# A change to a kernel

A Trainium2 kernel in raw Bass. Each change is traced through the code before it is run; then its result is given, and at the end why.

## The inputs

From the reference program:

~~~python
D_MODEL = 1024
BATCH = 1
SEQ = 256
DEPTH = 2
CHUNK = 64
Q_BLOCK = 128
HEAD_DIM = 64
A_HEADS = 8
A_KV_HEADS = 2
A_WINDOW = 128
A_WINDOW_CHUNKS = A_WINDOW // CHUNK
B_HEADS = 8
FORGET_BIAS_INIT = 2.0
C_HEADS = D_MODEL // (2 * HEAD_DIM)
A_Q = A_HEADS * HEAD_DIM
A_KV = A_KV_HEADS * HEAD_DIM
B_W = B_HEADS * HEAD_DIM
EVEN_IN = A_Q + 2 * A_KV + 3 * B_W + B_HEADS
EVEN_MIX = A_Q + B_W
C_QK = 2 * C_HEADS * HEAD_DIM
C_V = C_HEADS * 2 * HEAD_DIM
ODD_IN = 2 * C_QK + C_V
D_FF = 2816
N_EXPERTS = 8
TOP_K = 2
D_FF_EXPERT = 3584
MOE_BLOCK = 256
N_EVEN = (DEPTH + 1) // 2
N_ODD = DEPTH // 2
ALPHA = (2.0 * DEPTH) ** 0.25
BETA = (8.0 * DEPTH) ** -0.25
LN_EPS = 1e-5
RMS_EPS = 1e-5
NEG_INF = -1e30
kernel_name = "hybrid_swa_fox_diffattn_moe_deepnorm"
_drawn_inputs = setup_inputs
def setup_inputs(seed: int = 0) -> dict:
    key = jax.random.key(seed)
    ks = iter(jax.random.split(key, 32))
    def nrm(shape, scale):
        return scale * jax.random.normal(next(ks), shape, jnp.float32)
    D = D_MODEL
    return {
        "x": nrm((BATCH, SEQ, D), 1.0),
        "e_w_in": nrm((N_EVEN, D, EVEN_IN), D ** -0.5),
        "e_b_forget": FORGET_BIAS_INIT + nrm((N_EVEN, B_HEADS), 0.1),
        "e_sinks": nrm((N_EVEN, A_HEADS), 0.5),
        "e_w_out": nrm((N_EVEN, EVEN_MIX, D), BETA * EVEN_MIX ** -0.5),
        "e_ln1_g": 1.0 + nrm((N_EVEN, D), 0.02),
        "e_ln1_b": nrm((N_EVEN, D), 0.02),
        "e_w_gate": nrm((N_EVEN, D, D_FF), D ** -0.5),
        "e_w_up": nrm((N_EVEN, D, D_FF), D ** -0.5),
        "e_w_down": nrm((N_EVEN, D_FF, D), BETA * D_FF ** -0.5),
        "e_ln2_g": 1.0 + nrm((N_EVEN, D), 0.02),
        "e_ln2_b": nrm((N_EVEN, D), 0.02),
        "o_w_in": nrm((N_ODD, D, ODD_IN), D ** -0.5),
        "o_lambda_q1": nrm((N_ODD, HEAD_DIM), 0.1),
        "o_lambda_k1": nrm((N_ODD, HEAD_DIM), 0.1),
        "o_lambda_q2": nrm((N_ODD, HEAD_DIM), 0.1),
        "o_lambda_k2": nrm((N_ODD, HEAD_DIM), 0.1),
        "o_subln_g": 1.0 + nrm((N_ODD, 2 * HEAD_DIM), 0.02),
        "o_w_out": nrm((N_ODD, C_V, D), BETA * C_V ** -0.5),
        "o_ln1_g": 1.0 + nrm((N_ODD, D), 0.02),
        "o_ln1_b": nrm((N_ODD, D), 0.02),
        "o_w_router": nrm((N_ODD, D, N_EXPERTS), D ** -0.5),
        "o_w_gate": nrm((N_ODD, N_EXPERTS, D, D_FF_EXPERT), D ** -0.5),
        "o_w_up": nrm((N_ODD, N_EXPERTS, D, D_FF_EXPERT), D ** -0.5),
        "o_w_down": nrm((N_ODD, N_EXPERTS, D_FF_EXPERT, D), BETA * D_FF_EXPERT ** -0.5),
        "o_ln2_g": 1.0 + nrm((N_ODD, D), 0.02),
        "o_ln2_b": nrm((N_ODD, D), 0.02),
    }
def setup_inputs(seed=0):
    import zlib
    import numpy as np
    out = dict(_drawn_inputs(seed))
    spreads = {}
    factors = {'e_b_forget': 64.0,
     'e_sinks': 8.0,
     'o_lambda_q1': 3.264,
     'o_lambda_k1': 5.007,
     'o_lambda_q2': 3.233,
     'o_lambda_k2': 4.407,
     'o_subln_g': 7.521,
     'o_ln2_g': 7.793,
     'o_ln2_b': 7.844}
    for name, (base, spread) in spreads.items():
        noise = np.random.default_rng([zlib.crc32(name.encode()), seed]).standard_normal(out[name].shape)
        drawn = base * np.exp(spread * noise) if base else spread * noise
        out[name] = __import__('jax').numpy.asarray(drawn.astype(out[name].dtype))
    for name, factor in factors.items():
        out[name] = (out[name] * factor).astype(out[name].dtype)
    return out
~~~

## The kernel

This version passes the check below. Parts that the changes do not touch are left out, as marked.

~~~python
from contextlib import ExitStack
import numpy as np
import concourse.bass as bass
from concourse import mybir
ALU = mybir.AluOpType
ACT = mybir.ActivationFunctionType
AX_X = mybir.AxisListType.X
F32 = mybir.dt.float32
F32R = mybir.dt.float32r
I32 = mybir.dt.int32
P = 128
D = 1024
TOK = 256
TB = TOK // P
KT = D // P
CHUNK = 64
DH = 64
HEADS = 8
A_Q, A_KV, B_W = 512, 128, 512
D_FF = 2816
N_EXP = 8
D_FFE = 3584
ALPHA = 4.0 ** 0.25
EPS = 1e-5
LAMBDA_INIT = 0.8 - 0.6 * float(np.exp(-0.3))
BIG = 3.0e38
UNIT = 2048
FC = D_FF // 256
EC = D_FFE // 512
U_IN_E, U_OUT, U_FFN, U_IN_O = 10, 4, 3 * FC, 12
K_OUT_E = U_IN_E
K_FFN = K_OUT_E + U_OUT
K_IN_O = K_FFN + U_FFN
K_OUT_O = K_IN_O + U_IN_O
N_DENSE = K_OUT_O + U_OUT
PER_EXP = 6 * EC
SPLIT_AHEAD = 3
N_MOE = N_EXP * PER_EXP
N_PASS1 = N_MOE + SPLIT_AHEAD
DENSE_SLOTS = 7
SLOTS = 14
assert N_DENSE % DENSE_SLOTS == 0 and PER_EXP % SLOTS == 0
assert N_DENSE % SPLIT_AHEAD == 0 and PER_EXP % SPLIT_AHEAD == 0
FFN_ORDER = []
# ... lines 45 to 47 left out
EXP_ORDER = []
# ... lines 49 to 53 left out
C_ID, C_TRI, C_QS, C_IOTA, C_REV, C_TOK, C_ROW, C_END = 0, 128, 384, 388, 516, 524, 526, 534
BIAS_W = 384
B_A, B_B, B_C, B_END = 0, 384, 768, 1152
GROUPS = [("A", 0, 0), ("A", 1, 0), ("B", 0, 0), ("B", 1, 0),
          ("C", 0, 0), ("C", 1, 0), ("C", 0, 1), ("C", 1, 1)]
TR_BEFORE = [0]
for _kind, _qblk, _map in GROUPS:
    TR_BEFORE.append(TR_BEFORE[-1] + (2 * (_qblk + 1) if _kind != "C" or _map == 1 else 0))
WARM_START, WARM_FIRST, WARM_NORM = 9, 7, 12
WARM_ROUTE = (8, 4, 3, 8)
def hidden_after(what, c):
    if what == "up" and c in (0, FC - 1):
        return c
    if what == "down" and c + 1 < FC - 1:
        return c + 1
    return None
def slope(h):
    return 2.0 ** (-(h + 1))
def dense_slot(k):
    if k < N_DENSE:
        return k % DENSE_SLOTS, k // DENSE_SLOTS + 1
    return moe_slot(k - N_DENSE)
def moe_slot(m):
    s = (m + DENSE_SLOTS) % SLOTS
    return s, (N_DENSE // DENSE_SLOTS if s < DENSE_SLOTS else 0) + m // SLOTS + 1
LAST_SLOT = moe_slot(N_MOE - SLOTS)[0]
TAIL_BANKS = (7, 4, 0, 2)
PICK_AT = (26, 29, 32, 35)
ROWS_AT = (0, 2, 4, 6, 8, 10, 12)
def trunk(nc, x_in, w_dense, w_moe, cst, bias_cst, vec_rows, sinks, b_forget, lam_rows, subln, w_router, out):
    with ExitStack() as ctx:
        def sb(name, shape, dt=F32):
            return ctx.enter_context(nc.sbuf_tensor(name, shape, dt))
        def sem(name):
            return ctx.enter_context(nc.semaphore(name))
        raw = sb("raw", [P, SLOTS * UNIT])
        whi = sb("whi", [P, SPLIT_AHEAD, UNIT], F32R)
        wlo = sb("wlo", [P, SPLIT_AHEAD, UNIT], F32R)
        x = sb("x", [P, TB, D])
        acc = sb("acc", [P, TB, D])
        xt = sb("xt", [P, KT, 2, TOK], F32R)
# ... lines 95 to 120 left out
        cum_rows = nc.dram_tensor("cum_rows", (8, TOK), F32, kind="Internal").ap()
        pick_row = mx[:, 0, 0:2 * TB].bitcast(I32)
        pick_gate = rec[:, 0, 0:2 * TB]
        y_rows = nc.dram_tensor("y_rows", (N_EXP * P, D), F32, kind="Internal").ap()
        x_slots = nc.dram_tensor("x_slots", (N_EXP * P, D), F32, kind="Internal").ap()
        x_to = sb("x_to", [P, 2 * TB], I32)
        x_rows = nc.dram_tensor("x_rows", (TOK, D), F32, kind="Internal").ap()
# ... lines 128 to 137 left out
        S = [extra[:, 6144 + 2048 * i:8192 + 2048 * i].rearrange("p (h n) -> p h n", h=8) for i in range(2)]
# ... lines 139 to 141 left out
        PT = 2 * PT2 + [None, None, PT2[0], PT2[1]]
        PROB = 2 * S + [S[0], extra[:, 12288:14336].rearrange("p (h n) -> p h n", h=8), S[1], S[1]]
        def hidden(c):
            if c < FC - 1:
                return [t[:, :].rearrange("p (k n) -> p k n", k=2) for t in (hth, htl)]
            return xth[:, 0:2, :], xtl[:, 0:2, :]
# ... lines 148 to 162 left out
        def out_half(t, nn):
            return t[:, 4 - 4 * nn:8 - 4 * nn, P:TOK]
        def expert_hidden(c, f):
            if c < EC - 1:
                return hth[:, f * P:(f + 1) * P], htl[:, f * P:(f + 1) * P]
            return xth[:, f, P:TOK], xtl[:, f, P:TOK]
        def expert_hidden_all(c):
            if c < EC - 1:
                return [t[:, :].rearrange("p (k n) -> p k n", k=4) for t in (hth, htl)]
            return [t[:, 0:4, P:TOK] for t in (xth, xtl)]
        def part_bank(q):
            return ps[(2, 3, 0, 1)[q]]
        def out_bank(nn):
            return ps[5 + nn][:, :].rearrange("p (k n) -> p k n", k=4)
# ... lines 177 to 183 left out
        ps = [ctx.enter_context(nc.psum_tensor(f"ps{i}", [P, 512], F32)) for i in range(8)]
# ... lines 185 to 223 left out
        added = sem("norm_input_ready")
# ... lines 225 to 228 left out
        sum_rdy = sem("branch_sum_ready")
# ... lines 230 to 281 left out
        OUT_BANKS = [(0,), (1,), (2,), (3,), None, None, (0, 1), (2, 3)]
        def prob_banks(g):
            return (0, 1) if g == 3 else (6, 7)
        def tile_of(t, i):
            if t == 1:
                return i % 2, i // 2, (6, 7, 0, 1)[i]
            if t == 5:
                return i // 2, i % 2, i % 2
            return i // 2, i % 2, i
        BETWEEN = [{4: [("scores", 0, 4)], 5: [("turn", 0, 0), ("scores", 1, 0)],
# ... lines 292 to 296 left out
        def heads_in_psum(qblk):
            return [ps[OUT_BANKS[6 + qblk][h // 4]][:, (h % 4) * P:(h % 4) * P + P] for h in range(8)]
        VALUE_ORDER = (0, 1, 2, 3, 6, 7)
        SCORE_ORDER = (0, 2, 1, 3, 4, 6, 5, 7)
        def score_at(h):
            return ps[2 * (h % 2) + h // 4], (h // 2 % 2) * 256
        def unit(t, j):
            return t[:, j % SPLIT_AHEAD, :]
        def as_cols(t, j):
            return unit(t, j).rearrange("p (k n) -> p k n", k=KT)
        def as_rows(t, j):
            return unit(t, j).rearrange("p (k n) -> p k n", k=2)
        def as_half(t, j):
            return unit(t, j).rearrange("p (k n) -> p k n", k=4)
        def yb(tb, n):
            return ps[4 + 2 * tb + n]
# ... lines 313 to 315 left out
            def load(src, s):
                sp.dma_start(raw[:, s * UNIT:(s + 1) * UNIT], src).then_inc(loaded[s], 16)
# ... lines 318 to 348 left out
            def store(n):
                for tb in range(TB):
                    for c, done, before in ((slice(0, 512), x_half, 6), (slice(512, D), src_rdy, 8)):
                        sp.wait_ge(done, before + 2 * n + tb + 1)
                        sp.dma_start(out[0, tb * P:(tb + 1) * P, c], xo[:, tb, c]).then_inc(stored, 16)
# ... lines 354 to 393 left out
            def gather_rows(n):
                pool.wait_ge(ix_rdy, n - (N_EXP - 1))
                pool.wait_ge(ga_ps, n)
                pool.indirect_dma_start(out=xg, out_offset=None, in_=x_rows[:, :],
                                        in_offset=bass.IndirectOffsetOnAxis(ap=slot_tok[:, 0:1], axis=0),
                                        bounds_check=TOK - 1, oob_is_err=False).then_inc(ga_in, 16)
# ... lines 400 to 430 left out
            with pool.Else():
                pool.nop()
        @block.tensor
        def _(pe):
            mm = pe.matmul
            def three(o, lh, ll, rh, rl, start, stop):
                mm(o, lh, rh, start=start, stop=False)
                mm(o, lh, rl, start=False, stop=False)
                return mm(o, ll, rh, start=False, stop=stop)
            def keep_warm(n, bank, tile=ident):
                for _ in range(n):
                    mm(ps[bank][:, 0:P], tile, tile, start=True, stop=True)
            def turn(t, tiles=range(4), wait=True):
                src = acc if t in (1, 4) else x
                for j in tiles:
                    if j == 2 and t in (2, 3, 5):
                        keep_warm(WARM_NORM, 3)
                    tb, half, bank = tile_of(t, j)
                    if t == 0:
                        pe.wait_ge(x_here[tb], 16)
                        pe.wait_ge(c_in, 16)
                    elif t == 1:
                        pe.wait_ge(o_ev, 2 * half + tb + 1)
                    elif t == 4 or half == 1:
                        pe.wait_ge(src_rdy, 2 * (t - 2) + tb + 1)
                    else:
                        pe.wait_ge(x_half, 2 * (t - 2) + tb + 1)
                    for i in range(4):
                        kt = 4 * half + i
                        r = pe.transpose(ps[bank][:, i * P:(i + 1) * P], src[:, tb, kt * P:(kt + 1) * P], ident)
                    r.then_inc(xt_ps, 1)
                if wait:
                    turned(t, tiles[-1])
            def turned(t, i):
                pe.wait_ge(xth_rdy, 4 * t + i + 1)
                pe.wait_ge(xtl_rdy, 4 * t + i + 1)
            def to_rows(k, bank, t=None):
                h, l = as_cols(whi, k), as_cols(wlo, k)
                for b in range(2):
                    for kt in range(KT):
                        if t and (b, kt) == (0, 4):
                            turned(t, 3)
                        c = slice(b * P, b * P + P)
                        r = three(ps[bank][:, b * TOK:(b + 1) * TOK], h[:, kt, c], l[:, kt, c],
                                  xth[:, kt, :], xtl[:, kt, :], kt == 0, kt == KT - 1)
                return r
            def to_rows_wide(k, bank, t=None):
                h, l = as_cols(whi, k), as_cols(wlo, k)
                for b in range(2):
                    for kt in range(KT):
                        if t and (b, kt) == (0, 4):
                            turned(t, 3)
                        c = slice(b * P, b * P + P)
                        mm(ps[bank + b][:, :], h[:, kt, c], xt[:, kt, :, :], start=kt == 0, stop=False)
                        r = mm(ps[bank + b][:, 0:TOK], l[:, kt, c], xth[:, kt, :], start=False, stop=kt == KT - 1)
                return r
            def to_cols(k, bank, n, blocks=range(TB)):
                h, l = as_cols(whi, k), as_cols(wlo, k)
                for tb in blocks:
                    for kt in range(KT):
                        if (k, tb, kt) == (0, 0, KT // 2):
                            pe.wait_ge(lo_rdy, 1)
                        t = slice(tb * P, tb * P + P)
                        r = three(ps[bank][:, tb * 256:tb * 256 + n], xth[:, kt, t], xtl[:, kt, t],
                                  h[:, kt, 0:n], l[:, kt, 0:n], kt == 0, kt == KT - 1)
                return r
            def project(k0, kinds):
                g = 0 if k0 == 0 else 4
                seen = 0 if k0 == 0 else U_IN_E
                for i, width in enumerate(kinds):
                    k = k0 + i
                    if i >= 2:
                        pe.wait_ge(in_ev, seen + i - 1)
                    if k == 0:
                        pe.wait_ge(first_lo, 1)
                    else:
                        pe.wait_ge(lo_rdy, k + 1)
                    r = to_cols(k, 4 + i % 2, width) if width else to_rows(k, 4 + i % 2, 3 if k == K_IN_O else None)
                    r.then_inc(w_used, 1)
                    if k == 3:
                        cumulate()
                    for what, j, n in BETWEEN[g // 4].get(i, ()):
                        if n:
                            pe.wait_ge(in_ev, seen + n)
                        if what == "scores":
                            scores(j)
                        if what == "turn":
                            turn_probs(j)
                        if what == "values":
                            values(j)
            def scores(g):
                kind, qblk, mp = GROUPS[g]
                nk = P * (qblk + 1)
                q_cols = slice(qblk * P, qblk * P + P)
                if g in (2, 4):
                    pe.wait_ge(o_ev, g)
                elif g:
                    pe.wait_ge(s_max, 8 * g)
                for h in SCORE_ORDER:
                    rows = slice(64 * (h % 2), 64 * (h % 2) + 64)
                    if kind == "A":
                        q, kk = qa[rows, h // 2, q_cols], ka[rows, int(h // 4 != h % 2), 0:nk]
                    elif kind == "B":
                        q, kk = qb[rows, h // 2, q_cols], kb[rows, h // 2, 0:nk]
                    else:
                        b = 4 * mp + h // 2
                        q, kk = qo[rows, b, q_cols], ko[rows, b, 0:nk]
                    bank, c0 = score_at(h)
                    r = mm(bank[:, c0:c0 + nk], q, kk, start=True, stop=True)
                    if h & 2:
                        r.then_inc(s_ps, 1)
            def cumulate():
                pe.wait_ge(fg_v, 4)
                mm(ps[6][:, 0:8], tri, logf[:, 0, :], start=True, stop=True)
                mm(ps[6][:, 8:16], ones, logf[:, 0, :], start=True, stop=False)
                mm(ps[6][:, 8:16], tri, logf[:, 1, :], start=False, stop=True).then_inc(cum_ps, 1)
                o = ps[7][0:8, 0:TOK]
                mm(o[:, 0:P], logf[:, 0, :], tri, start=True, stop=True)
                mm(o[:, P:TOK], logf[:, 0, :], ones, start=True, stop=False)
                mm(o[:, P:TOK], logf[:, 1, :], tri, start=False, stop=True).then_inc(cum_ps, 1)
            def turn_probs(g):
                n = TR_BEFORE[g]
# ... lines 553 to 566 left out
            def values(g):
                kind, qblk, _ = GROUPS[g]
                pe.wait_ge(pt_ev, TR_BEFORE[g] + qblk + 1)
                if g == 0:
                    pe.wait_ge(s_max, 8 * 2)
                if g == 6:
                    pe.wait_ge(s_max, 8 * len(GROUPS))
                for h in range(8):
                    if h == 4:
                        pe.wait_ge(pt_ev, TR_BEFORE[g + 1])
                    if (g, h) == (6, 6):
                        pe.wait_ge(in_ev, U_IN_E + U_IN_O)
                    if kind == "C":
                        o = ps[OUT_BANKS[g][h // 4]][:, (h % 4) * P:(h % 4) * P + P]
                    else:
                        o = ps[OUT_BANKS[g][0]][:, h * DH:(h + 1) * DH]
                    for kt in range(qblk + 1):
                        if kind == "A":
                            v = ve[:, kt, (h // 4) * DH:(h // 4) * DH + DH]
                        elif kind == "B":
                            v = ve[:, kt, A_KV + h * DH:A_KV + (h + 1) * DH]
                        else:
                            v = vo[:, kt, h * P:(h + 1) * P]
                        r = mm(o, PT[g][:, kt, h * P:(h + 1) * P], v, start=kt == 0, stop=kt == qblk)
                r.then_inc(o_ps, 1)
            def mix(k, tb, first, last, lh, ll, parts=range(4)):
                h, l = as_rows(whi, k), as_rows(wlo, k)
                for i in parts:
                    r2, n = (i % 2, i // 2) if last else (i // 2, i % 2)
                    c = slice(n * 512, n * 512 + 512)
                    r = three(yb(tb, n)[:, :], lh(r2, tb), ll(r2, tb), h[:, r2, c], l[:, r2, c],
                              first and r2 == 0, last and r2 == 1)
                    if last and i == 1:
                        r.then_inc(y_left, 1)
                if tb == 1 and parts[-1] == 3:
                    r.then_inc(w_used, 1)
                elif last:
                    r.then_inc(sum_rdy, 1)
            def out_rows(k0, u, tb, parts=range(4)):
                pe.wait_ge(lo_rdy, k0 + u + 1)
                mix(k0 + u, tb, u == 0, u == U_OUT - 1,
                    lambda r2, tb: xth[:, 2 * u + r2, tb * P:(tb + 1) * P],
                    lambda r2, tb: xtl[:, 2 * u + r2, tb * P:(tb + 1) * P], parts)
            def even_end():
                k0 = K_OUT_E
                turn(1, (0, 1), False)
                scores(3)
                turned(1, 1)
                turn_probs(2)
                pe.wait_ge(in_ev, U_IN_E)
                out_rows(k0, 0, 0)
                pe.wait_ge(pt_ev, TR_BEFORE[3])
                out_rows(k0, 0, 1)
                turn_probs(3)
                values(2)
                values(3)
                out_rows(k0, 1, 0)
                turn(1, (2, 3), False)
                out_rows(k0, 1, 1)
                turned(1, 3)
                for tb in range(TB):
                    out_rows(k0, 2, tb)
                    out_rows(k0, 3, tb)
            def odd_end():
                k0 = K_OUT_O
                values(7)
                turn(4, (0, 1), False)
                turned(4, 0)
                out_rows(k0, 0, 0)
                out_rows(k0, 1, 0)
                turn(4, (2, 3), False)
                turned(4, 1)
                out_rows(k0, 2, 0)
                turned(4, 3)
                for u in range(2):
                    out_rows(k0, u, 1)
                out_rows(k0, 2, 1, range(2))
                out_rows(k0, 3, 0)
                out_rows(k0, 2, 1, range(2, 4))
                out_rows(k0, 3, 1)
            def down(c, tb, k):
                h, l = hidden(c)
                mix(k, tb, c == 0, c == FC - 1,
                    lambda r2, tb: h[:, r2, tb * P:(tb + 1) * P],
                    lambda r2, tb: l[:, r2, tb * P:(tb + 1) * P])
            pe.wait_ge(zeroed, 1)
            keep_warm(WARM_START, 5, htmp[:, 0:P])
            turn(0)
            keep_warm(WARM_FIRST, 5)
            project(0, [256] + 7 * [None] + [256, 256])
            even_end()
            turn(2, wait=False)
            turned(2, 2)
            for i, (what, c) in enumerate(FFN_ORDER):
                k = K_FFN + i
                pe.wait_ge(lo_rdy, k + 1)
                if what == "down":
                    if c < FC - 2:
                        pe.wait_ge(f_lo, c + 1)
                        down(c, 0, k)
                        down(c, 1, k)
                    elif c == FC - 1:
                        pe.wait_ge(f_lo, c)
                        down(c - 1, 0, k - 1)
                        pe.wait_ge(f_lo, c + 1)
                        down(c, 0, k)
                        down(c - 1, 1, k - 1)
                        down(c, 1, k)
                else:
                    if c:
                        pe.wait_ge(f_gate if what == "gate" else f_up, c)
                    r = to_rows_wide(k, 0 if what == "gate" else 2, 2 if i == 0 else None)
                    r.then_inc(w_used, 1)
            turn(3, wait=False)
            turned(3, 2)
            project(K_IN_O, 8 * [None] + 4 * [256])
            odd_end()
            chosen = rt[10]
            def clear_part(q):
                mm(part_bank(q)[:, 0:2 * P], y[:, 0:P], y[:, 0:2 * P], start=True, stop=False)
            def gather_part(q, tb):
                for kt in (2 * q + 1, 2 * q):
                    first = q == 2 and tb == 0 and kt == 2 * q + 1
                    c = slice(0 if first else (kt % 2) * P, (kt % 2) * P + P)
                    r = mm(part_bank(q)[:, c], x[:, tb, kt * P:(kt + 1) * P],
                           work[:, 1024 - P:1024 + P] if first else ohot[:, tb, :],
                           start=first, stop=tb == TB - 1 and kt == 2 * q)
                return r
            def gather_last_part():
                for kt in (6, 7):
                    for tb in range(TB):
                        r = mm(part_bank(3)[:, (kt % 2) * P:(kt % 2) * P + P], x[:, tb, kt * P:(kt + 1) * P],
                               ohot[:, tb, :], start=tb == 0, stop=tb == TB - 1)
                return r
            def logits(tb):
                for kt in range(KT):
                    if kt % 4 == 0:
                        pe.wait_ge(xth_rdy, 4 * 5 + 2 * tb + kt // 4 + 1)
                    r = mm(ps[4 + tb][:, 0:N_EXP], xt_plain[tb][:, kt, :], wr[:, kt, :],
                           start=kt == 0, stop=kt == KT - 1)
                    if tb == 1 and kt == 3:
                        pe.wait_ge(sel_rdy, 1)
                        mm(ps[6][:, 0:8], tri, chosen[:, 0, :], start=True, stop=True).then_inc(pos0_ps, 1)
                r.then_inc(lg_ps, 1)
            def turn_router(tb):
                for half in range(2):
                    if half == 0:
                        pe.wait_ge(x_half, 4 + tb + 1)
                    else:
                        pe.wait_ge(src_rdy, 6 + tb + 1)
                    for i in range(4):
                        kt = 4 * half + i
                        r = pe.transpose(ps[half][:, i * P:(i + 1) * P], x[:, tb, kt * P:(kt + 1) * P], ident)
                    r.then_inc(xt_ps, 1)
# ... lines 721 to 734 left out
            pe.wait_ge(sel_rdy, 2)
            mm(ps[4][:, 256:264], tri, chosen[:, 1, :], start=False, stop=True).then_inc(pos_ps, 1)
            mm(ps[7][0:1, 0:8], ones[:, 0:1], chosen[:, 0, :], start=True, stop=False)
            mm(ps[7][0:1, 0:8], ones[:, 0:1], chosen[:, 1, :], start=False, stop=True).then_inc(cnt_ps, 1)
            keep_warm(WARM_ROUTE[2], 5)
            def first_gather():
                pe.wait_ge(oh_rdy, 1)
                for q in range(4):
                    r = gather_part(q, 1) if q < 3 else gather_last_part()
                    if q == 3:
                        r.then_inc(ga_ps, 1)
                    else:
                        r.then_inc(g0_ps, 1)
            def find_rows(n):
                pe.wait_ge(oh_rdy, n - (N_EXP - 3))
                for tb in range(TB):
                    r = mm(ps[7][:, 256:257], ohot[:, tb, :], con[:, C_TOK + tb:C_TOK + tb + 1],
                           start=tb == 0, stop=tb == TB - 1)
                r.then_inc(ix_ps, 1)
            def turn_rows(n):
                pe.wait_ge(ga_in, n * 16)
                for kt in range(KT):
                    bank = ps[1 if kt < 4 else 3]
                    r = pe.transpose(bank[:, (kt % 4) * P:(kt % 4) * P + P], xg[:, kt * P:(kt + 1) * P], ident)
                r.then_inc(ga_ps, 1)
            def scatter(n, tb):
                if tb == 0:
                    pe.wait_ge(yl_rdy, n - (N_EXP - 1))
                    pe.wait_ge(oht_rdy, n - (N_EXP - 1))
                for nn in range(2):
                    i = 2 * tb + nn
                    if tb == 1:
                        pe.wait_ge(sc_acc, n * 4 - (4 * N_EXP - (i - 1)))
                    bank = ps[7 if i % 2 == 0 else 4]
                    mm(bank[:, :], ohot_t[:, tb * P:(tb + 1) * P], out_half(xth, nn), start=True, stop=False)
                    mm(bank[:, :], ohot_t[:, tb * P:(tb + 1) * P], out_half(xtl, nn),
                       start=False, stop=True).then_inc(sc_ps, 1)
            def scatter_last(n, nn):
# ... lines 773 to 785 left out
                for tb in range(TB):
                    mm(ps[TAIL_BANKS[2 * nn + tb]][:, :], ohot_t[:, tb * P:(tb + 1) * P], out_half(xtl, nn),
                       start=False, stop=True).then_inc(tail_ps, 1)
            def expert(e, last=False, again=False):
                def hidden_t(c):
                    pe.wait_ge(m_h, e * EC + (c + 1))
                    if c == 0 and again:
                        pe.wait_ge(sc_acc, e * 4 - (4 * N_EXP - 4))
                    for i in range(4):
                        r = pe.transpose(ps[4][:, i * P:(i + 1) * P], htmp[:, i * P:(i + 1) * P], ident)
                    r.then_inc(m_tr, 1)
                def down(c, half, j, r2, n):
                    hh, hl = expert_hidden(c, 2 * half + r2)
                    cc = slice(n * 512, n * 512 + 512)
                    return three(ps[5 + n][:, :], hh, hl, as_rows(whi, j)[:, r2, cc], as_rows(wlo, j)[:, r2, cc],
                                 c == 0 and half == 0 and r2 == 0, c == EC - 1 and half == 1 and r2 == 1)
# ... lines 802 to 874 left out
        def _(act):
            A = act.activation
            def hi(wait, used, j, slot):
                act.wait_ge(loaded[slot], wait)
                if used is not None:
                    act.wait_ge(w_used, used)
                A(unit(whi, j), raw[:, slot * UNIT:(slot + 1) * UNIT], ACT.Copy).then_inc(hi_rdy, 1)
            def split(k):
                s, n = dense_slot(k)
                hi(16 * n, k - SPLIT_AHEAD + 1 if k >= SPLIT_AHEAD else None, k, s)
            def splits(k):
                if k + 2 not in (K_FFN, K_IN_O, N_DENSE):
                    split(k + SPLIT_AHEAD)
            def turned(t, tiles=range(4)):
                for i in tiles:
                    tb, half, bank = tile_of(t, i)
                    act.wait_ge(xt_ps, 4 * t + i + 1)
                    A(xt_plain[tb][:, 4 * half:4 * half + 4, :] if t == 5 else
                      xth[:, 4 * half:4 * half + 4, tb * P:(tb + 1) * P],
                      ps[bank][:, :].rearrange("p (k n) -> p k n", k=4), ACT.Copy).then_inc(xth_rdy, 1)
            chained = [0]
            def link(r):
                chained[0] += 1
                r.then_inc(act_self, 1)
                act.wait_ge(act_self, chained[0])
            def root(i, v, n):
                A(std[:, i, 0:v.shape[1]], v, ACT.Sqrt, bias=eps[:, 0:1], scale=1.0 / n).then_inc(std_rdy, 1)
            def norm_root(n, tb):
                st = stats[:, tb, :]
                act.wait_ge(mean_rdy, 2 * n + tb + 1)
                link(A(spare[:, 1024:2048], acc[:, tb, :], ACT.Square, bias=st[:, 3:4], accum_out=st[:, 4:5]))
                root(tb, st[:, 4:5], D)
            def norm(k, n, t):
                A(stats[:, 0, 5:6], eps[:, 0:1], ACT.Sqrt)
                norm_root(n, 0)
                if t == 5:
                    turned(t, (0, 1))
                norm_root(n, 1)
                turned(t, (2, 3) if t == 5 else range(4))
                split(k - 1 + SPLIT_AHEAD)
            def exps(g):
                act.wait_ge(neg_rdy, g + 1)
                nk = P * (GROUPS[g][1] + 1)
                for h in range(8):
                    A(PROB[g][:, h, 0:nk], PROB[g][:, h, 0:nk], ACT.Exp, bias=negm[:, g % 2, h:h + 1],
                      accum_out=sm[:, g % 4, h:h + 1]).then_inc(e_rdy, 1)
                if GROUPS[g][0] == "A":
                    A(den[:, g % 2, :], den[:, g % 2, :], ACT.Exp).then_inc(snk_exp, 1)
            def probs_out(g):
                n = TR_BEFORE[g]
                if g == 1:
                    act.wait_ge(bb_rdy, 1)
                if g >= 2:
                    act.wait_ge(o_ps, min(g - 1, 4))
# ... lines 929 to 936 left out
            def between(layer, i):
                steps = BETWEEN[layer].get(i, ())
                for what, g, _ in steps[::-1] if layer else steps:
                    if what == "scores":
                        exps(g)
                    if what == "turn":
                        probs_out(g)
            def even_end():
                turned(1, (0, 1))
                probs_out(2)
                exps(3)
                probs_out(3)
                split(U_IN_E - 1 + SPLIT_AHEAD)
                turned(1, (2, 3))
            def evac_even(i):
                b = ps[4 + i % 2][:, :].rearrange("p (b t) -> p b t", b=2)
                act.wait_ge(w_used, i + 1)
                if i == 0:
                    A(ve[:, :, 0:A_KV], b[:, :, 0:A_KV], ACT.Copy)
                    r = A(fz[:, 0, :].rearrange("p (t n) -> p t n", t=TB), b[:, :, A_KV:A_KV + 8], ACT.Copy)
                elif i < 3:
                    for s in range(2):
                        blk = 2 * (i - 1) + s
                        r = A(qa[:, blk, :], b[:, s, :], ACT.Copy, scale=con[:, C_QS + blk:C_QS + blk + 1])
                elif i == 3:
                    r = A(ka[:, :, :], b, ACT.Copy)
                elif i < 6:
                    r = A(qb[:, 2 * (i - 4):2 * (i - 4) + 2, :], b, ACT.Copy, scale=DH ** -0.5)
                elif i < 8:
# ... lines 966 to 987 left out
            act.wait_ge(first_in, 16)
            A(whi[:, 0, 0:UNIT // 2], raw[:, 0:UNIT // 2], ACT.Copy).then_inc(first_hi, 1)
            act.wait_ge(loaded[0], 16)
            A(whi[:, 0, UNIT // 2:UNIT], raw[:, UNIT // 2:UNIT], ACT.Copy).then_inc(hi_rdy, 1)
            split(1)
            split(2)
# ... lines 994 to 1060 left out
            def gathered(n):
                for q in range(2):
                    act.wait_ge(ga_ps, n + 1)
                    r = A(xth[:, 4 * q:4 * q + 4, 0:P], ps[1 + 2 * q][:, :].rearrange("p (k n) -> p k n", k=4), ACT.Copy)
                r.then_inc(ga_hi, 1)
            def gated(e, j, c):
                act.wait_ge(w_used, e * PER_EXP + (N_DENSE + j + 1))
                A(htmp[:, :], ps[c % 2][:, :], ACT.Silu).then_inc(m_silu, 1)
            def hidden_hi(e, c):
                act.wait_ge(m_tr, e * EC + (c + 1))
                A(expert_hidden_all(c)[0], ps[4][:, :].rearrange("p (k n) -> p k n", k=4), ACT.Copy).then_inc(m_hi, 1)
            def expert(e, last=False, again=False):
                for j, (what, c, half) in enumerate(EXP_ORDER):
                    s, n = moe_slot(j + SPLIT_AHEAD)
# ... lines 1075 to 1133 left out
        def _(dve):
            chained = [0]
            def link(r):
                chained[0] += 1
                r.then_inc(dve_self, 1)
                dve.wait_ge(dve_self, chained[0])
            def lo(count, j, slot):
                dve.wait_ge(hi_rdy, count)
                dve.tensor_tensor(unit(wlo, j), raw[:, slot * UNIT:(slot + 1) * UNIT],
                                  unit(whi, j).bitcast(F32), ALU.subtract).then_inc(lo_rdy, 1)
            def split(k):
                lo(k + 1, k, dense_slot(k)[0])
            def splits(k):
                if k + 2 not in (K_FFN, K_IN_O, N_DENSE):
                    split(k + SPLIT_AHEAD)
            def turned(t, tiles=range(4)):
                for i in tiles:
                    tb, half, bank = tile_of(t, i)
                    part = (slice(None), slice(4 * half, 4 * half + 4), slice(tb * P, (tb + 1) * P))
                    dve.wait_ge(xth_rdy, 4 * t + i + 1)
                    dve.tensor_tensor(xtl[part], ps[bank][:, :].rearrange("p (k n) -> p k n", k=4),
                                      xth[part].bitcast(F32), ALU.subtract).then_inc(xtl_rdy, 1)
# ... lines 1156 to 1222 left out
            def head_norm_end(qblk):
                dve.wait_ge(std_rdy, 5 + qblk)
                link(dve.reciprocal(std[:, qblk, :], std[:, qblk, :]))
                link(dve.tensor_tensor(std[:, qblk, :], std[:, qblk, :], rec[:, qblk, :], ALU.mult))
                for h, o in enumerate(heads_in_psum(qblk)):
                    r = dve.scalar_tensor_tensor(out=acc[:, qblk, h * P:(h + 1) * P], in0=o,
                                                 scalar=std[:, qblk, h:h + 1], in1=sub_g,
                                                 op0=ALU.mult, op1=ALU.mult)
                r.then_inc(src_rdy, 1)
            def between(layer, i):
                for what, g, _ in BETWEEN[layer].get(i, ()):
                    if what == "scores":
                        score_max(g)
                    if what == "values" and layer == 0:
                        head_out(g)
            def even_end():
                turned(1, (0, 1))
                score_max(3)
                head_out(2)
                head_out(3)
                split(U_IN_E - 1 + SPLIT_AHEAD)
                turned(1, (2, 3))
            def odd_end():
                head_norm(0)
                head_norm_end(0)
                turned(4, (0, 1))
                split(K_OUT_O - 1 + SPLIT_AHEAD)
                head_norm(1)
                head_norm_end(1)
                turned(4, (2, 3))
            def negated_mean(tb):
                dve.tensor_scalar(stats[:, tb, 3:4], stats[:, tb, 0:1], stats[:, tb, 1:2], -1.0 / D,
                                  ALU.add, ALU.mult).then_inc(mean_rdy, 1)
            def norm_sum(k, n, tb):
                for h in range(2):
                    if h == 0:
                        dve.wait_ge(y_left, 2 * n + tb + 1)
                    elif tb == 0:
                        dve.wait_ge(sum_rdy, n + 1)
                    else:
                        dve.wait_ge(w_used, k + 1)
                    c = slice(h * 512, h * 512 + 512)
                    dve.scalar_tensor_tensor(out=acc[:, tb, c], in0=x[:, tb, c], scalar=ALPHA,
                                             in1=yb(tb, h)[:, :], op0=ALU.mult, op1=ALU.add,
                                             accum_out=stats[:, tb, h:h + 1]).then_inc(added, 1)
                dve.wait_ge(added, 4 * n + 2 * tb + 2)
                negated_mean(tb)
            def norm_end(n, tb, roots, gb):
                if tb == 0:
                    dve.wait_ge(gb_in, 16 * (n + 1))
                dve.wait_ge(mean_rdy, 2 * n + tb + 1)
                link(dve.scalar_tensor_tensor(out=x[:, tb, :], in0=acc[:, tb, :], scalar=stats[:, tb, 3:4],
                                              in1=gb[:, 0, :], op0=ALU.add, op1=ALU.mult))
                dve.wait_ge(std_rdy, roots + tb + 1)
                link(dve.reciprocal(std[:, tb, 0:1], std[:, tb, 0:1]))
                for c, done in ((slice(0, 512), x_half), (slice(512, D), src_rdy)):
                    dve.scalar_tensor_tensor(out=x[:, tb, c], in0=x[:, tb, c], scalar=std[:, tb, 0:1],
                                             in1=gb[:, 1, c], op0=ALU.mult, op1=ALU.add).then_inc(done, 1)
            def norm(k, n, roots, t):
                norm_sum(k, n, 0)
                norm_end(n, 0, roots, gb_extra)
                norm_sum(k, n, 1)
                norm_end(n, 1, roots, gb_extra)
                if k < N_DENSE - 1:
                    turned(t)
                    split(k - 1 + SPLIT_AHEAD)
            dve.memset(htmp[:, 0:P], 0.0).then_inc(zeroed, 1)
            link(dve.memset(eps[:, :], EPS))
            dve.wait_ge(c_in, 16)
            turned(0)
            for part, ready, done in ((slice(0, UNIT // 2), first_hi, first_lo), (slice(UNIT // 2, UNIT), hi_rdy, lo_rdy)):
                dve.wait_ge(ready, 1)
                dve.tensor_tensor(wlo[:, 0, part], raw[:, part], whi[:, 0, part].bitcast(F32), ALU.subtract).then_inc(done, 1)
            split(1)
            split(2)
            for k in range(N_DENSE):
                if k < U_IN_E:
                    between(0, k)
                if K_IN_O <= k < K_OUT_O:
                    between(1, k - K_IN_O)
                if k == K_FFN - 1:
                    norm(k, 0, 0, 2)
                if K_FFN <= k < K_IN_O:
                    what, c = FFN_ORDER[k - K_FFN]
                    if what != "down":
                        n0, o, done = (0, gate_sum, f_gate) if what == "gate" else (2, up_sum, f_up)
                        for b in range(2):
                            dve.wait_ge(f_part, 4 * c + n0 + b + 1)
# ... lines 1311 to 1325 left out
                if k == 5:
                    dve.wait_ge(cum_in, 16)
                    for h in range(8):
                        for b in range(TB):
                            c = slice(P * b, P * b + P * (b + 1))
                            r = dve.scalar_tensor_tensor(
                                out=biasb[:, h, c], in0=cum_all[:, h, 0:P * (b + 1)],
# ... lines 1333 to 1382 left out
            def over(a):
                return a.unsqueeze(2).to_broadcast([P, TB, 8])
            def pick_top(tb, src, m, c, k1):
                link(dve.tensor_reduce(m[:, tb:tb + 1], src, AX_X, ALU.max))
                link(dve.scalar_tensor_tensor(out=c[:, tb, :], in0=src, scalar=m[:, tb:tb + 1], in1=revidx,
                                              op0=ALU.is_equal, op1=ALU.mult))
                link(dve.tensor_reduce(k1[:, tb:tb + 1], c[:, tb, :], AX_X, ALU.max))
# ... lines 1390 to 1411 left out
            def slot_rows():
                link(dve.tensor_scalar(g1o, pos, P + 0.5, 4096.0, ALU.is_gt, ALU.mult))
                link(dve.tensor_tensor(g1o, g1o, pos, ALU.add))
                link(dve.tensor_tensor(g1o, g1o, con[:, C_ROW:C_ROW + N_EXP].unsqueeze(1).to_broadcast([P, TB, 8]), ALU.add))
                link(dve.tensor_tensor(oh2, chosen, oh1, ALU.subtract))
                for i, oh in enumerate((oh1, oh2)):
                    link(dve.tensor_tensor(g2o, g1o, oh, ALU.mult))
                    link(dve.tensor_reduce(r1[4], g2o, AX_X, ALU.add))
                    r = dve.tensor_copy(x_to[:, :].rearrange("p (t i) -> p i t", i=2)[:, i, :], r1[4])
                r.then_inc(x_to_rdy, 1)
            def expert_out_lo(n, last):
                for nn in range(2):
                    dve.wait_ge(ye_rdy, 2 * n + (nn + 2))
                    r = dve.tensor_tensor(out_half(xtl, nn), out_bank(nn), out_half(xth, nn).bitcast(F32), ALU.subtract)
                    if nn == 1:
                        r.then_inc(yl_rdy, 1)
                    elif last:
                        r.then_inc(y_first, 1)
                        scattered_last(N_EXP, 0)
            def one_hot(n, e):
                for tb in range(TB):
                    r = dve.tensor_scalar(ohot[:, tb, :], iota, posm[:, tb, bass.ds(e, 1)], None, ALU.is_equal)
                r.then_inc(oh_rdy, 1)
            def gathered(n):
                dve.wait_ge(ga_hi, n + 1)
                for q in range(2):
                    part = (slice(None), slice(4 * q, 4 * q + 4), slice(0, P))
                    r = dve.tensor_tensor(xtl[part], ps[1 + 2 * q][:, :].rearrange("p (k n) -> p k n", k=4),
                                          xth[part].bitcast(F32), ALU.subtract)
                r.then_inc(ga_lo, 1)
            def scattered(n, tb):
                for nn in range(2):
                    i = 2 * tb + nn
                    o = acc[:, tb, nn * 512:(nn + 1) * 512]
                    dve.wait_ge(sc_ps, n * 4 - (4 * N_EXP - (i + 1)))
                    dve.scalar_tensor_tensor(out=o, in0=ps[7 if i % 2 == 0 else 4][:, :],
                                             scalar=gates[:, tb, bass.ds(n, 1)], in1=o,
                                             op0=ALU.mult, op1=ALU.add).then_inc(sc_acc, 1)
            def scattered_last(n, nn):
                for tb in range(TB):
                    o = acc[:, tb, nn * 512:(nn + 1) * 512]
                    dve.wait_ge(tail_ps, 4 * (n // N_EXP - 1) + 2 * nn + tb + 1)
                    dve.scalar_tensor_tensor(out=o, in0=ps[TAIL_BANKS[2 * nn + tb]][:, :],
                                             scalar=gates[:, tb, n:n + 1], in1=o, op0=ALU.mult, op1=ALU.add,
                                             accum_out=stats[:, tb, nn:nn + 1]).then_inc(tail_acc, 1)
            def gated(e, c):
                dve.wait_ge(m_silu, e * EC + (c + 1))
                dve.tensor_tensor(htmp[:, :], htmp[:, :], ps[2 + c % 2][:, :], ALU.mult).then_inc(m_h, 1)
            def hidden_lo(e, c):
                dve.wait_ge(m_hi, e * EC + (c + 1))
                h, l = expert_hidden_all(c)
                dve.tensor_tensor(l, ps[4][:, :].rearrange("p (k n) -> p k n", k=4), h.bitcast(F32),
                                  ALU.subtract).then_inc(m_lo, 1)
            def picked_sum(i):
                if i == 0:
                    dve.wait_ge(pick_in, 16 * 2 * TB)
                o = acc[:, i // 2, :]
                link(dve.scalar_tensor_tensor(out=o, in0=picked[i], scalar=pick_gate[:, i:i + 1], in1=o,
                                              op0=ALU.mult, op1=ALU.add))
            def expert(e, last=False, again=False):
                for j, (what, c, half) in enumerate(EXP_ORDER):
                    if last and j in ROWS_AT:
# ... lines 1474 to 1610 left out
def col_units(w):
    n = w.shape[1] // 256
    return w.reshape(KT, P, n, 256).transpose(2, 1, 0, 3).reshape(n, P, UNIT)
def row_units(w):
    n = w.shape[0] // 256
    return w.reshape(n, 2, P, D).transpose(0, 2, 1, 3).reshape(n, P, UNIT)
def dense_stream(e_w_in, e_w_out, e_w_gate, e_w_up, e_w_down, o_w_in, o_w_out):
    w = e_w_in
    k0 = A_Q
# ... lines 1620 to 1624 left out
    gate, up, down = col_units(e_w_gate), col_units(e_w_up), row_units(e_w_down)
# ... lines 1626 to 1632 left out
        for j, (what, c, half) in enumerate(EXP_ORDER):
# ... lines 1634 to 1642 left out
def kernel(**inputs):
# ... lines 1644 to 1664 left out
    args = [nc.dram_tensor(k, v.shape, mybir.dt.from_np(v.dtype), kind="ExternalInput").ap()
            for k, v in arrays.items()]
    out = nc.dram_tensor("out", (1, TOK, D), F32, kind="ExternalOutput").ap()
# ... lines 1668 to 1671 left out
~~~

## The check

Each version is built for the chip and then run in the instruction-level simulator with its race detector on. The run must end, and the outputs must be finite and agree with the reference within bounds. A version can fail by a data race, a semaphore race, a deadlock, NaN or inf, wrong values, a read of memory that it has not written, or a refusal by the build. The simulator fills memory that was never written with NaN and refuses most reads of bytes that still belong to an earlier tile.

## Change 1, to the kernel above

~~~diff
--- before.py
+++ after.py
@@ -443,7 +443,7 @@
             def turn(t, tiles=range(4), wait=True):
                 src = acc if t in (1, 4) else x
                 for j in tiles:
-                    if j == 2 and t in (2, 3, 5):
+                    if j == 2 and t == 3:
                         keep_warm(WARM_NORM, 3)
                     tb, half, bank = tile_of(t, j)
                     if t == 0:
@@ -474,15 +474,28 @@
                         r = three(ps[bank][:, b * TOK:(b + 1) * TOK], h[:, kt, c], l[:, kt, c],
                                   xth[:, kt, :], xtl[:, kt, :], kt == 0, kt == KT - 1)
                 return r
-            def to_rows_wide(k, bank, t=None):
+            def to_rows_wide(k, bank):
                 h, l = as_cols(whi, k), as_cols(wlo, k)
                 for b in range(2):
                     for kt in range(KT):
-                        if t and (b, kt) == (0, 4):
-                            turned(t, 3)
                         c = slice(b * P, b * P + P)
                         mm(ps[bank + b][:, :], h[:, kt, c], xt[:, kt, :, :], start=kt == 0, stop=False)
                         r = mm(ps[bank + b][:, 0:TOK], l[:, kt, c], xth[:, kt, :], start=False, stop=kt == KT - 1)
+                return r
+            def to_rows_by_blocks(k, bank, t):
+                h, l = as_cols(whi, k), as_cols(wlo, k)
+                for tb in range(TB):
+                    m = slice(tb * P, tb * P + P)
+                    for b in range(2):
+                        o = ps[bank + b][:, :].rearrange("p (s t) -> p s t", s=2)[:, :, m]
+                        for kt in range(KT):
+                            if b == 0 and kt % 4 == 0:
+                                turned(t, 2 * tb + kt // 4)
+                            if (tb, b) == (0, 1) and kt in (1, 4):
+                                turn(t, (2 + kt // 4,), False)
+                            c = slice(b * P, b * P + P)
+                            mm(o, h[:, kt, c], xt[:, kt, :, m], start=kt == 0, stop=False)
+                            r = mm(o, l[:, kt, c], xt[:, kt, :, m], start=False, stop=kt == KT - 1)
                 return r
             def to_cols(k, bank, n, blocks=range(TB)):
                 h, l = as_cols(whi, k), as_cols(wlo, k)
@@ -624,9 +637,12 @@
                 turn(1, (2, 3), False)
                 out_rows(k0, 1, 1)
                 turned(1, 3)
-                for tb in range(TB):
-                    out_rows(k0, 2, tb)
-                    out_rows(k0, 3, tb)
+                out_rows(k0, 2, 0)
+                out_rows(k0, 3, 0)
+                out_rows(k0, 2, 1)
+                out_rows(k0, 3, 1, range(3))
+                turn(2, (0, 1), False)
+                out_rows(k0, 3, 1, range(3, 4))
             def odd_end():
                 k0 = K_OUT_O
                 values(7)
@@ -655,8 +671,6 @@
             keep_warm(WARM_FIRST, 5)
             project(0, [256] + 7 * [None] + [256, 256])
             even_end()
-            turn(2, wait=False)
-            turned(2, 2)
             for i, (what, c) in enumerate(FFN_ORDER):
                 k = K_FFN + i
                 pe.wait_ge(lo_rdy, k + 1)
@@ -675,7 +689,10 @@
                 else:
                     if c:
                         pe.wait_ge(f_gate if what == "gate" else f_up, c)
-                    r = to_rows_wide(k, 0 if what == "gate" else 2, 2 if i == 0 else None)
+                    if i == 0:
+                        r = to_rows_by_blocks(k, 0, 2)
+                    else:
+                        r = to_rows_wide(k, 0 if what == "gate" else 2)
                     r.then_inc(w_used, 1)
             turn(3, wait=False)
             turned(3, 2)
@@ -907,10 +924,10 @@
             def norm(k, n, t):
                 A(stats[:, 0, 5:6], eps[:, 0:1], ACT.Sqrt)
                 norm_root(n, 0)
-                if t == 5:
+                if t != 3:
                     turned(t, (0, 1))
                 norm_root(n, 1)
-                turned(t, (2, 3) if t == 5 else range(4))
+                turned(t, range(4) if t == 3 else (2, 3))
                 split(k - 1 + SPLIT_AHEAD)
             def exps(g):
                 act.wait_ge(neg_rdy, g + 1)
@@ -1282,9 +1299,11 @@
                 norm_sum(k, n, 0)
                 norm_end(n, 0, roots, gb_extra)
                 norm_sum(k, n, 1)
+                if t == 2:
+                    turned(t, (0, 1))
                 norm_end(n, 1, roots, gb_extra)
                 if k < N_DENSE - 1:
-                    turned(t)
+                    turned(t, (2, 3) if t == 2 else range(4))
                     split(k - 1 + SPLIT_AHEAD)
             dve.memset(htmp[:, 0:P], 0.0).then_inc(zeroed, 1)
             link(dve.memset(eps[:, :], EPS))
~~~

### Trace

1. The hunks, in order.
- `turn`: `keep_warm(WARM_NORM, 3)` now only for t = 3.
- `to_rows_wide`: loses `t` and its `turned(t, 3)`.
- `to_rows_by_blocks`: new; writes `ps[bank]` and `ps[bank+1]` in token halves, with `turned` waits and `turn` calls inside.
- `even_end`: splits the last `out_rows` of tb 1 into `range(3)` and `range(3, 4)`, with `turn(2, (0, 1), False)` between. Semaphores `y_left`, `sum_rdy`, `w_used`, `xt_ps`; banks 4 to 7, 0, 1.
- Main PE body: `turn(2, wait=False)` and `turned(2, 2)` removed.
- FFN loop: the first unit uses the new function.
- ACT `norm`: t = 2 now turns tiles (0, 1) before `norm_root(n, 1)`.
- DVE `norm`: t = 2 turns (0, 1) before `norm_end(n, 1)`, then (2, 3).

2. `keep_warm` writes only ps[3][:, 0:128]. The `wait=False` turns have no wait inside it, so removing it takes no wait away.

3. Is some wait lost with the two removed lines? `turn(2)` held the four x waits, and `turn(2, (0, 1), False)` plus `turn(t, (2 + kt // 4,), False)` call the same body for tiles 0, 1, 2, 3. Waits: tile 0 `x_half` >= 1, tile 1 `src_rdy` >= 1, tile 2 `x_half` >= 2, tile 3 `src_rdy` >= 2. `turned(2, 2)` is replaced by `turned(t, 2 * tb + kt // 4)`, which covers tiles 0 to 3 in turn. Nothing is missing.

4. Does the early turn deadlock? PE stops at tile 0 for `x_half` >= 1. DVE at k = 13 runs `norm_sum(13, 0, 0)`, which needs `y_left` >= 1 and `sum_rdy` >= 1; both are attached to `out_rows(k0, 3, 0)`, issued earlier. DVE then gives `mean_rdy` 1, ACT's `norm_root(0, 0)` gives `std_rdy` 1, and `norm_end` gives `x_half` 1 and `src_rdy` 1. PE transposes, `xt_ps` becomes 9 and 10, and it continues to part 3, whose `w_used` becomes 14. DVE `norm_sum` for tb 1 wants `y_left` >= 2 (part i = 1, before the turn) and `w_used` >= 14. ACT turns tiles 0, 1 (xt_ps 9, 10), then waits `mean_rdy` 2, which DVE gives from `norm_sum(…, 1)` before its own `turned(t, (0, 1))`. No cycle here.

5. Inside `to_rows_by_blocks`: (tb, b) = (0, 0) waits for tiles 0 and 1. At (0, 1), kt = 1, PE waits `x_half` >= 2, produced by DVE `norm_end(0, 1)`, which follows DVE's `turned(2, (0, 1))`; that needs only `xth_rdy` 10, already driven. At kt = 4 comes tile 3. Then (1, 0) waits for tiles 2 and 3. The `lo_rdy` >= 15 before it is unit 14, split by DVE at k = 11, and unit 15 is the one that `norm` defers. It proceeds.

6. Banks: tiles 0 and 1 go to banks 0 and 1. Their last readers were the t = 1 tiles 2 and 3 in banks 0 and 1, closed by `turned(1, 3)`. The new matmuls write bank 0 after `turned(2, 0)` and bank 1 after `turned(2, 1)`. Tiles 2 and 3 use banks 2 and 3, where `values(2)` and `values(3)` wrote; the turn of t = 1 waited `o_ev` up to 4 first.

7. Accumulation: each (tb, b) group starts at kt = 0 in `ps[bank + b]`, and b = 0 of tb = 1 begins after tb = 0's group is finished. The Trainium skill says `first_mm` clears bits, not data, over the whole bank; tb 0's columns are complete, so they keep their sums. The transposes between go to banks 2 and 3. Output [128, 2, 128] is 256 columns in two runs of 128, matching `xt[:, kt, :, m]`. The second matmul adds l times the low half too, a tiny term.

8. xth overwrite: ACT writes tile 0 and 1 into columns 0:128 while PE may still run part 3 of tb 1, which reads columns 128:256. The tb 0 parts were issued before the transposes whose `xt_ps` ACT awaits; MATMULs complete in program order. Disjoint or ordered.

9. Counts of the split mix. For `out_rows(k0, 3, 1, range(3))`, `last` is true (u = 3) and `parts[-1]` is 2. i = 1 gives `r.then_inc(y_left, 1)`. Then `if tb == 1 and parts[-1] == 3` is false, so `elif last: r.then_inc(sum_rdy, 1)` fires on the i = 2 matmul. Part `range(3, 4)` gives `w_used` once and no `y_left`. Totals after `even_end`: `y_left` 2, `w_used` right, `sum_rdy` 2, where one was meant (the tb 0 call).
   The odd layer's split, `out_rows(k0, 2, 1, range(2))`, has u = 2, so `last` is false and nothing extra occurs there.

10. Does the extra count matter? `norm_sum` for tb = 0, h = 1 does `dve.wait_ge(sum_rdy, n + 1)`. At n = 0 it wants 1, met by the tb 0 call. At n = 1, after the FFN, it wants 2, already met before the FFN started. The intended increment is in `down(c, 0, k)` at c = FC - 1 = 10: i = 0, 1 are n = 0 (ps[4]) and `y_left` becomes 3 at i = 1; i = 2, 3 are n = 1, six matmuls into `yb(0, 1)` = ps[5], and `sum_rdy` follows.
    DVE at h = 0 waits `y_left` >= 3, reads ps[4], then at h = 1 passes `sum_rdy` >= 2 at once and reads ps[5].

11. Is there another line that orders that read? Between the two ops of `norm_sum` there is only this wait; `added` and `negated_mean` come after. The `y_left` increment precedes the i = 2 and 3 matmuls in PE order, so it says nothing of them. Thus DVE's read of ps[5] and PE's accumulating writes of ps[5] run with no order. By the skill's timings, one 512-column PSUM read is roughly 0.66 µs, and six 512-column matmuls take around 1.3 µs warm by the isolated gap, so overlap is likely as well as unordered. The skill also calls a TensorE write with a VectorE read in one bank and quadrant a collision.

12. Later: n = 2 would be a count early too; its printed wait is the same `sum_rdy` in `norm_sum` if used. All increments come from PE in order, so the semaphore itself is not raced. The `else` branch for tb 1 uses `w_used`, which stays correct.

13. Weighing: the turn, bank and xth moves close. The surplus `sum_rdy` increment is certain on every schedule and leaves the FFN norm's read of ps[5] unordered against PE's writes. Wrong values could follow, but the unordered access is met first. The forecast is a data race on PSUM bank 5.

Verdict before the run: it fails with a data race (chance of passing: 4 in 100).

### Result

The version failed with a data race.

~~~text
PsumBankConflict: PSUM bank conflict (core 0): DVE READ(ps5) and the earlier PE WRITE(ps5) both use PSUM bank 5, partitions 0-31, and nothing orders them: the earlier instruction is PE instruction #1750 and engine DVE is only synchronized with PE instructions through #1744.
Prior Instruction I-3309 :  PE Matmult out=[dt.float32@ps5_set:[[512, 128], [1, 512]]] in=[dt.float32r@whi_set+3584:[[6144, 128], [1, 512]], dt.float32r@xt_set+768:[[4096, 128], [1, 128]]] start_tensor_calc=False stop_tensor_calc=True tile_size=(128, 128) tile_position=(0, 0)  update:S[branch_sum_ready]++1
Current Instruction I-8279 : DVE TensorScalarPtr wait:S[branch_sum_ready]>=2 out=[dt.float32@acc_set+512:[[2048, 128], [1, 512]], dt.float32@stats_set+1:[[12, 128], [1, 1]]] in=[dt.float32@x_set+512:[[2048, 128], [1, 512]], 1.4142135623730951, dt.float32@ps5_set:[[512, 128], [1, 512]]] op0=AluOpType.mult reverse0=False op1=AluOpType.add reverse1=False apply_transpose=False is_tensor_scalar_addr=False is_scalar_tensor_tensor=True is_tensor_tensor_scan=False negate_second_output=False  update:S[norm_input_ready]++1
~~~

## Trying a fix

Steps 9 to 11 found this: the surplus `sum_rdy` from `range(3)` lets DVE's `branch_sum_ready` >= 2 pass early. DVE knows PE only through #1744, `y_left`'s matmul; #1750, six later, finishes ps5. `mix` must raise `sum_rdy` for tb 0 only, keeping the split.

~~~diff
--- before.py
+++ after.py
@@ -614,5 +614,5 @@
                 if tb == 1 and parts[-1] == 3:
                     r.then_inc(w_used, 1)
-                elif last:
+                elif last and tb == 0:
                     r.then_inc(sum_rdy, 1)
             def out_rows(k0, u, tb, parts=range(4)):
~~~

Each branch sum now raises `sum_rdy` once, from its complete tb 0 call, so count 2 comes only from the matmul that ends ps5 in the FFN. The tb 1 call still raises `w_used` once, at part 3, and the split calls of the odd layer behave as before. No wait is added, and each wait on `sum_rdy` still gets its count from a tb 0 call that PE issues before it waits for that norm, so no new cycle arises. What remains is a fault after the FFN norm that the race hid, though that code is unchanged by the move, and a value error in the block-wise first unit; both look unlikely. Chance of passing: 92 in 100.

The patched version passed the check.

The run confirms that, with the surplus increment gone, the check finds nothing more in the simulator; the patched version was not run on a chip. The patch cures the fault: the read of `ps[5]` again waits for the call that completes it. It adds no wait and takes back no part of the change. Another place to mend is the same branch written as `elif last and parts[-1] == 3:`, which no run tested.

## Why change 1 failed

The rule is that a wait for a count orders a read only if no earlier increment can stand in for the one it was meant to count. It comes from the code: `norm_sum` waits for `sum_rdy` >= n + 1, so each norm needs exactly one increment from `mix`. Before change 1, every `tb` 1 call with `last` true ended at part 3, so `elif last` never met `tb` 1.

A chip is exposed too (not run): the Trainium skill's page on PSUM says a TensorE write and a VectorE read in one bank and quadrant at once raise `PSUM_COLLISION`, and colliding reads mostly return wrong data. A read that falls earlier takes a partial sum.

The trace in hindsight. The forecast was right. Steps 9, 10 and 11 decided it, and the message confirms the bank, the semaphore and the distance of six matmuls. Step 12 rests partly on lines left out, since the call for n = 2 is not printed; a race for n = 2 is likely but was not run, and the patched version lacks its cause. The repair leaves the turns, banks and by-blocks matmuls of steps 3 to 8 as they were, so its pass settles those doubts for the simulator.

To carry over. When a call is split into partial ranges, run each part through the branches that choose which semaphore to increment, and recount every wait on it in later layers, since a surplus can satisfy its own wait harmlessly and release the next one early.
